# A change to a kernel

A Trainium2 kernel in raw Bass. Each change is traced through the code before it is run; then its result is given, and at the end why.

## The inputs

From the reference program:

~~~python
D_MODEL = 1024
BATCH = 1
SEQ = 512
DEPTH = 1
HGRN_HEADS = 4
HGRN_DK = 128
HGRN_DV = 128
HGRN_WIDTH = HGRN_HEADS * HGRN_DV
HGRN_CHUNK = 64
ATT_HEADS = 8
ATT_DH = 64
ATT_WIDTH = ATT_HEADS * ATT_DH
IDX_HEADS = 8
IDX_DIM = 64
TOPK_MAX = 256
Q_BLOCK = 128
N_BUCKETS = 32
MAX_DISTANCE = 128
MIX_WIDTH = HGRN_WIDTH + ATT_WIDTH
FFN_HIDDEN = -(-8 * D_MODEL // (3 * 256)) * 256
EPS = 1e-6
PROJ_SIZES = (HGRN_HEADS * HGRN_DK,
              HGRN_HEADS * HGRN_DK,
              HGRN_WIDTH,
              HGRN_WIDTH,
              ATT_WIDTH,
              ATT_WIDTH,
              ATT_WIDTH,
              IDX_HEADS * IDX_DIM,
              IDX_DIM,
              IDX_HEADS)
PROJ_TOTAL = sum(PROJ_SIZES)
PROJ_SPLITS = tuple(int(v) for v in np.cumsum(PROJ_SIZES)[:-1])
kernel_name = "hymba_hgrn2_dsa_sandwich_block"
_drawn_inputs = setup_inputs
def setup_inputs(seed: int = 0) -> dict:
    key = jax.random.key(seed)
    ks = jax.random.split(key, 14)
    f32 = jnp.float32
    n = lambda k, shape, s: jax.random.normal(k, shape, f32) * s
    return {
        "x": n(ks[0], (BATCH, SEQ, D_MODEL), 1.0),
        "w_in": n(ks[1], (DEPTH, D_MODEL, PROJ_TOTAL), D_MODEL ** -0.5),
        "lb_logits": n(ks[2], (DEPTH + 1, HGRN_HEADS * HGRN_DK), 0.5),
        "hgrn_gnorm": 1.0 + n(ks[3], (DEPTH, HGRN_DV), 0.1),
        "rel_bias": n(ks[4], (N_BUCKETS, ATT_HEADS), 0.5),
        "w_o": n(ks[5], (DEPTH, MIX_WIDTH, D_MODEL), MIX_WIDTH ** -0.5),
        "norm_pre_mix": 1.0 + n(ks[6], (DEPTH, D_MODEL), 0.1),
        "norm_post_mix": 1.0 + n(ks[7], (DEPTH, D_MODEL), 0.1),
        "norm_pre_ffn": 1.0 + n(ks[8], (DEPTH, D_MODEL), 0.1),
        "norm_post_ffn": 1.0 + n(ks[9], (DEPTH, D_MODEL), 0.1),
        "w_gate": n(ks[10], (DEPTH, D_MODEL, FFN_HIDDEN), D_MODEL ** -0.5),
        "w_up": n(ks[11], (DEPTH, D_MODEL, FFN_HIDDEN), D_MODEL ** -0.5),
        "w_down": n(ks[12], (DEPTH, FFN_HIDDEN, D_MODEL), FFN_HIDDEN ** -0.5),
    }
def setup_inputs(seed=0):
    import zlib
    import numpy as np
    out = dict(_drawn_inputs(seed))
    spreads = {}
    factors = {}
    for name, (base, spread) in spreads.items():
        noise = np.random.default_rng([zlib.crc32(name.encode()), seed]).standard_normal(out[name].shape)
        drawn = base * np.exp(spread * noise) if base else spread * noise
        out[name] = __import__('jax').numpy.asarray(drawn.astype(out[name].dtype))
    for name, factor in factors.items():
        out[name] = (out[name] * factor).astype(out[name].dtype)
    return out
~~~

## The kernel

This version passes the check below. Parts that the changes do not touch are left out, as marked.

~~~python
from contextlib import ExitStack
import numpy as np
import concourse.bass as bass
from concourse import mybir
P = 128
F32 = mybir.dt.float32
F32R = mybir.dt.float32r
U32 = mybir.dt.uint32
ALU = mybir.AluOpType
ACT = mybir.ActivationFunctionType
AX = mybir.AxisListType
HEADS_A, DK = 4, 128
HEADS_B, DH = 8, 64
# ... lines 14 to 26 left out
def hymba_layer(nc, x, w_in, lb_logits, hgrn_gnorm, rel_bias, w_o, norm_pre_mix, norm_post_mix,
                norm_pre_ffn, norm_post_ffn, w_gate, w_up, w_down, onehot, out):
    _, S, D = x.shape
    F = w_gate.shape[2]
    TB = S // P
    KT = D // P
    FT = F // P
    W = HEADS_A * DK
    TOP = min(TOPK_MAX, S // 4)
    assert (S, D, W, TB, KT, FT, TOP) == (512, 1024, 512, 4, 8, 22, 128)
    CH = KT * 256
    x_d, out_d = x[0], out[0]
    wi, wo, wg, wu, wd = w_in[0], w_o[0], w_gate[0], w_up[0], w_down[0]
    gscr = nc.dram_tensor("bias_by_distance", [HEADS_B, P, S + P], F32, kind="Internal").ap()
    SEG = {"f": W, "q": 0, "i": 2 * W, "g": 3 * W, "aq": 4 * W, "ak": 5 * W, "av": 6 * W, "iq": 7 * W}
    chunks = [("iq", 0), ("iq", 1), ("ikw", 0)]
    chunks += [(s, c) for s in ("f", "q", "i", "av", "g", "aq", "ak") for c in range(2)]
    J_WO = len(chunks)
    chunks += [("wo", c) for c in range(KT // 2)]
    J_FF = len(chunks)
    for c in range(FT // 2):
        chunks += [("gate", c), ("up", c)]
    J_DN = len(chunks)
    chunks += [("down", c) for c in range(FT // 2)]
    NCH = len(chunks)
    IKW = DH + HEADS_B
    groups = []
    for j in range(J_WO):
        for m in range(1 if chunks[j][0] == "ikw" else 2):
            groups.append((j, chunks[j][0], chunks[j][1], m))
    first_group = {}
    for g, (j, kind, c, m) in enumerate(groups):
        first_group.setdefault(kind, g)
    LEVELS = [64, 32, 16, 8, 4, 2, 1]
# ... lines 61 to 67 stand in the diff
    with ExitStack() as ctx:
        def sb(name, shape, dt=F32):
            return ctx.enter_context(nc.sbuf_tensor(name, shape, dt))
        def sem(name):
            return ctx.enter_context(nc.semaphore(name))
        PS = ctx.enter_context(nc.psum_tensor("PS", [P, 8, 512], F32))
        hT_hi = sb("hT_hi", [P, KT, S], F32R)
        hT_lo = sb("hT_lo", [P, KT, S], F32R)
        raw = sb("raw", [P, 2, CH])
        w_hi = sb("w_hi", [P, 2, CH], F32R)
        w_lo = sb("w_lo", [P, 2, CH], F32R)
        ident = sb("ident", [P, P])
        lmask = sb("lmask", [P, len(LEVELS), 64])
        M0 = sb("M0", [P, P])
        iw = sb("iw", [P, TB, HEADS_B])
        ss = sb("ss", [P, 40])
        ms = sb("ms", [P, 40])
        rstd = sb("rstd", [P, 40])
# ... lines 86 to 91 left out
        mx = sb("mx", [P, UNITS])
        nm = sb("nm", [P, UNITS])
        sm = sb("sm", [P, UNITS])
        rs = sb("rs", [P, UNITS])
        N1, N2 = FT * 2 * S, 7936
# ... lines 97 to 99 left out
        with ExitStack() as low:
            low.enter_context(nc.sbuf_tensor("A1_front", [P, 6144], F32))
            QK = low.enter_context(nc.sbuf_tensor("QK", [P, 3, HEADS_B, S], F32R))
        ff = sb("ff", [P, FT, 2, S], F32R)
        A2 = sb("A2", [P, N2])
        def a1(o, n):
            return A1[:, o:o + n]
        QS, QX, KS = QK[:, 0], QK[:, 1], QK[:, 2]
        gT, ya, av = a1(0, 2048), a1(2048, 2048), a1(4096, 2048)
        gain_in, iwT = a1(4096, 1024), a1(5120, 512)
        V = a1(6144, 2048)
        Z = [a1(8192, 2048), a1(10240, 2048)]
        Sd = a1(12288, 2048).rearrange("p (c n) -> p c n", c=TB)
        So = a1(14336, 3072).rearrange("p (i n) -> p i n", i=len(PAIRS))
        UX, LX = a1(17408, 512), a1(17920, 512)
        xin = a1(18432, 4096).rearrange("p (t d) -> p t d", t=TB)
        rl = [a1(18432, 512), a1(18944, 512)]
# ... lines 117 to 122 stand in the diff
        bT = A2[:, 4096:6144]
        oh_sb, tab, g_sb = A2[0:N_BUCKETS, 4096:4736], A2[0:N_BUCKETS, 4736:4744], A2[0:HEADS_B, 4768:5408]
        gain_mid = A2[:, 4096:6144].rearrange("p (a d) -> p a d", a=2)
        sig = [A2[:, 4096:4608], A2[:, 4608:5120]]
        fraw = [A2[:, 5120:5632], A2[:, 5632:6144]]
        SC = {1: A2[:, 6144:6400], 2: A2[:, 6400:6784], 3: A2[:, 6784:7296]}
        gain_out = A2[:, 6144:7168]
        Bh = A2[:, 0:4096].rearrange("p (h c) -> p h c", h=HEADS_B)
        junk = a1(18432, 1024)
# ... lines 132 to 137 left out
        STACKED = [g for g in range(len(groups)) if groups[g][1] in ("iq", "ikw", "aq", "ak")]
        s_rows = sem("row_chunk_used")
        s_ss = sem("sumsq_ready")
        s_rs = sem("rstd_ready")
        s_pool = sem("pool_chain")
        s_dve = sem("dve_chain")
# ... lines 144 to 179 left out
        s_ya = sem("hgrn_o_sbuf")
        s_yn = sem("hgrn_y_normed")
        s_yt = sem("hgrn_yT_psum")
        s_yg = sem("hgrn_yT_gated")
        s_bm = sem("bias_mask")
# ... lines 185 to 199 stand in the diff
        s_fr = sem("ff_raw_ready")
        s_fhi = sem("ff_hi_ready")
        s_flo = sem("ff_lo_ready")
        s_go = sem("gain_out_landed")
        s_dn = sem("down_psum")
        s_fin = sem("final_ready")
# ... lines 206 to 211 stand in the diff
        for t in range(2, TB):
            NORMS += [("mix", t), ("ffn", t - 1)]
# ... lines 214 to 219 stand in the diff
            elif j < J_FF:
                eng.wait_ge(*((s_wo, TB) if j == J_FF - 1 else (s_rows, j - J_WO + 1)))
            elif j < J_DN:
                eng.wait_ge(s_gu, 2 * (j - J_FF + 1))
            else:
                eng.wait_ge(s_rows, KT // 2 - 1 + j - J_DN + 1)
        def raw_src(j):
            kind, c = chunks[j]
            if kind == "ikw":
                return wi[:, 8 * W:8 * W + IKW].rearrange("(k p) n -> p k n", p=P)
# ... lines 230 to 235 left out
        def slot(t, j):
            kind = chunks[j][0]
            if kind == "ikw":
                return t[:, j % 2, 0:KT * IKW].rearrange("p (k n) -> p k n", k=KT)
            return t[:, j % 2, :].rearrange("p (k n) -> p k n", k=2 if kind in ("wo", "down") else KT)
# ... lines 241 to 245 left out
        def _(sp):
            for t in range(TB):
                sp.dma_start(xin[:, t, :], x_d[t * P:(t + 1) * P, :]).then_inc(s_x[t], 16)
                if t == 0:
                    sp.dma_start(gain_in, norm_pre_mix[0, :].partition_broadcast(P)).then_inc(s_gin, 16)
            for j in range(NCH):
                if j >= 2:
# ... lines 253 to 261 stand in the diff
            def link(ins):
                n_chain[0] += 1
                ins.then_inc(s_pool, 1)
                pool.wait_ge(s_pool, n_chain[0])
            def inv_root(col, n, width):
                link(pool.tensor_scalar(ms[:, col:col + n], ss[:, col:col + n], 1.0 / width, EPS, ALU.mult, ALU.add))
                pool.tensor_tensor(rstd[:, col:col + n], ms[:, col:col + n], mhalf[:, 0:n], ALU.pow).then_inc(s_rs, 1)
            link(pool.memset(ident[:, :], 0.0))
            pool.affine_select(out=ident[:, :], in_=ident[:, :], compare_op=ALU.not_equal, fill=1.0, base=0,
                               pattern=[[-1, P]], channel_multiplier=1).then_inc(s_const, 1)
            link(pool.memset(mhalf[:, :], -0.5))
            for t in range(TB):
                pool.wait_ge(s_ss, norm("in", t))
                inv_root(t, 1, D)
            link(pool.memset(lmask[:, :, :], 1.0))
            for l, z in enumerate(LEVELS):
                v = lmask[:, l, :].rearrange("p (n z) -> p n z", z=z)
                link(pool.affine_select(out=v, in_=v, compare_op=ALU.is_ge, fill=0.0, base=0,
                                        pattern=[[-2 * z, 64 // z], [0, z]], channel_multiplier=1))
                link(pool.affine_select(out=v, in_=v, compare_op=ALU.is_ge, fill=0.0, base=z - 1,
                                        pattern=[[2 * z, 64 // z], [0, z]], channel_multiplier=-1))
            link(pool.memset(M0[:, :], 0.0))
# ... lines 284 to 287 left out
            link(pool.memset(Z[1], 1.0))
# ... lines 289 to 295 left out
            for l, z in enumerate(LEVELS):
# ... lines 297 to 300 left out
                edge = b4[:, :, 0, z - 1:z].to_broadcast([P, S * HEADS_A // (2 * z), z])
# ... lines 302 to 305 left out
            end = b3[:, :, P - 1:P].to_broadcast([P, HEADS_A * TB, P])
# ... lines 307 to 315 left out
            for a, gain in enumerate((norm_post_mix, norm_pre_ffn)):
                pool.dma_start(gain_mid[:, a, :], gain[0, :].partition_broadcast(P)).then_inc(s_mid, 16)
            pool.wait_ge(s_ss, norm("hgrn", 0))
            inv_root(16, 16, DK)
            pool.wait_ge(s_bh, 16 * HEADS_B)
            for u in range(UNITS):
                b, h = divmod(u, HEADS_B)
# ... lines 323 to 325 left out
                if u >= 2:
                    pool.wait_ge(s_nm, u - 1)
                M = M0[:, :] if b == 0 else SC[b]
                pool.tensor_tensor(BM[u % 2][:, 0:n], Bh[:, h, (TB - 1 - b) * P:S], M, ALU.add).then_inc(s_bm, 1)
            pool.wait_ge(s_bm, UNITS)
            for t in range(TB):
                pool.dma_start(x2[:, t, :], x_d[t * P:(t + 1) * P, :]).then_inc(s_mid, 16)
            for k in range(TB + 1):
                if k < TB:
                    pool.wait_ge(s_ss, norm("mix", k))
                    inv_root(4 + k, 1, D)
                if k >= 1:
                    pool.wait_ge(s_ss, norm("ffn", k - 1))
                    inv_root(8 + k - 1, 1, D)
            pool.dma_start(gain_out, norm_post_ffn[0, :].partition_broadcast(P)).then_inc(s_go, 16)
            for t in range(TB):
                pool.wait_ge(s_ss, norm("out", t))
                inv_root(12 + t, 1, D)
        @block.scalar
        def _(act):
            def split(j):
                act.wait_ge(s_raw[j % 2], 16 * (j // 2 + 1))
                if j >= 2:
                    used(act, j - 2)
                act.activation(slot(w_hi, j), slot(raw, j), ACT.Copy).then_inc(s_hi, 1)
            def turn_hi(n, banks, t):
                act.wait_ge(s_hps, n + 1)
                act.activation(hT_hi[:, :, t * P:(t + 1) * P],
                               PS[:, banks:banks + 2, :].rearrange("p a (k t) -> p (a k) t", t=P),
                               ACT.Copy).then_inc(s_hhi, 1)
# ... lines 356 to 359 left out
            for t in range(TB):
                act.wait_ge(s_x[t], 16)
                if t:
                    act.wait_ge(s_ss, t)
                act.activation(ya[:, 0:D], xin[:, t, :], ACT.Square, accum_out=ss[:, t:t + 1]).then_inc(s_ss, 1)
            act.wait_ge(s_gps, 1)
            act.activation(g_sb[:, 0:S], PS[0:HEADS_B, 0, :], ACT.Copy)
            act.activation(g_sb[:, S:S + P], PS[0:HEADS_B, 1, 0:P], ACT.Copy).then_inc(s_gsb, 1)
            act.wait_ge(s_lbm, 1)
            act.activation(lbw[:, 1:3, :], lbt[:, :, :], ACT.Exp).then_inc(s_lbe, 1)
            for t in range(TB):
# ... lines 371 to 376 stand in the diff
                j, kind, c, m = groups[g]
                act.wait_ge(s_proj, g + 1)
                ps = PS[:, g % 4, :]
                done = s_ev[g % 4]
                h = 2 * c + m
                if kind in ("iq", "aq"):
                    if kind == "aq":
                        act.wait_ge(s_o, TB)
                    for e in range(2):
                        scale = DH ** -0.5 if kind == "aq" else 1.0
                        act.activation(QS[0:DH, 2 * h + e, :], ps[e * DH:(e + 1) * DH, :], ACT.Copy, scale=scale)
                        o = act.activation(QX[DH:P, 2 * h + e, :], ps[e * DH:(e + 1) * DH, :], ACT.Copy, scale=scale)
                    o.then_inc(s_sth, 1)
                elif kind == "ak":
                    for e in range(2):
                        o = act.activation(KS[0:DH, 2 * h + e, :], ps[e * DH:(e + 1) * DH, :], ACT.Copy)
                    o.then_inc(s_sth, 1)
                elif kind == "ikw":
                    act.wait_ge(s_hx, TB)
                    act.activation(KS[0:DH, 0, :], ps[0:DH, :], ACT.Copy)
                    act.activation(iwT[DH:IKW, :], ps[DH:IKW, :], ACT.Copy).then_inc(s_sth, 1)
                elif kind == "f":
                    if g == first_group["f"]:
                        act.wait_ge(s_gst, 16)
                    act.activation(hb(kT, h), ps, ACT.Sigmoid).then_inc(done, 1)
                elif kind in ("q", "g"):
                    act.activation(hb(qT if kind == "q" else gT, h), ps, ACT.Sigmoid).then_inc(s_sig, 1)
                else:
                    dst = (V if kind == "i" else av).rearrange("p (t n) -> p t n", t=TB)
                    act.activation(dst[:, 2 * m:2 * m + 2, c * 256:(c + 1) * 256],
                                   ps.rearrange("p (t n) -> p t n", t=2), ACT.Copy).then_inc(done, 1)
            def level_exp(l):
                act.wait_ge(s_D, l + 1)
                act.activation(Z[l % 2], Z[l % 2], ACT.Exp).then_inc(s_E, 1)
# ... lines 411 to 419 stand in the diff
                        act.wait_ge(s_dot, u + 1)
                        if u >= 2:
                            act.wait_ge(s_sc, u - 1)
                        act.activation(rl[u % 2][:, 0:n], PS[:, 4 + u % 2, 0:n], ACT.Relu).then_inc(s_rl, 1)
                if g == first_group["q"] - 1:
                    act.wait_ge(s_f, 1)
                    act.activation(Z[0], bT, ACT.Ln).then_inc(s_ln, 1)
                if g == G_DIAG:
# ... lines 428 to 433 left out
                if g == G_OFF:
                    for i in range(len(PAIRS)):
                        act.wait_ge(s_off, i + 1)
                        act.activation(So[:, i, :], PS[:, 4 + i % 4, :], ACT.Copy).then_inc(s_ofs, 1)
                if g == G_YNORM:
                    act.wait_ge(s_ya, TB)
                    for i in range(16):
                        if i == 8:
                            o.then_inc(s_half, 1)
                            act.wait_ge(s_half, 1)
# ... lines 444 to 474 stand in the diff
            split(J_WO + 4)
            for k in range(TB + 2):
                if k < TB:
                    act.wait_ge(s_wo, k + 1)
                    act.wait_ge(s_ss, norm("mix", k) - 1)
                    act.activation(junk, PS[:, 2 * k:2 * k + 2, :].rearrange("p a n -> p (a n)"),
                                   ACT.Square, accum_out=ss[:, 4 + k:5 + k]).then_inc(s_ss, 1)
                if 1 <= k <= TB:
                    act.wait_ge(s_x2, k)
                    act.wait_ge(s_ss, norm("ffn", k - 1) - 1)
                    act.activation(junk, x2[:, k - 1, :], ACT.Square, accum_out=ss[:, 7 + k:8 + k]).then_inc(s_ss, 1)
                if k >= 2:
                    turn_hi(TB + k - 2, 2 * (k - 2), k - 2)
            split(J_FF + 1)
            for i in range(FT // 2):
                split(J_FF + 2 * i + 2)
                for f in (2 * i, 2 * i + 1):
                    act.wait_ge(s_gu, 2 * (f // 2) * 2 + (f % 2) + 1)
                    if f >= 2:
                        act.wait_ge(s_fr, f - 1)
                    act.activation(sig[f % 2], PS[:, f % 2, :], ACT.Sigmoid).then_inc(s_fs, 1)
                act.wait_ge(s_fr, 2 * i + 1)
                act.activation(ff[:, 2 * i, 0, :], fraw[0], ACT.Copy).then_inc(s_fhi, 1)
                split(J_FF + 2 * i + 3)
                act.wait_ge(s_fr, 2 * i + 2)
                act.activation(ff[:, 2 * i + 1, 0, :], fraw[1], ACT.Copy).then_inc(s_fhi, 1)
            for j in range(J_DN + 2, NCH):
                split(j)
            for t in range(TB):
                act.wait_ge(s_dn, t + 1)
                act.wait_ge(s_ss, norm("out", t) - 1)
                act.activation(raw[:, t % 2, 0:D], PS[:, 2 * t:2 * t + 2, :].rearrange("p a n -> p (a n)"),
                               ACT.Square, accum_out=ss[:, 12 + t:13 + t]).then_inc(s_ss, 1)
        @block.vector
        def _(dve):
            n_chain = [0]
            def link(ins):
                n_chain[0] += 1
                ins.then_inc(s_dve, 1)
                dve.wait_ge(s_dve, n_chain[0])
            def split(j):
                dve.wait_ge(s_hi, j + 1)
                dve.tensor_tensor(slot(w_lo, j), slot(raw, j), slot(w_hi, j).bitcast(F32),
                                  ALU.subtract).then_inc(s_lo, 1)
            def turn_lo(n, banks, t):
                dve.wait_ge(s_hhi, n + 1)
                dve.tensor_tensor(hT_lo[:, :, t * P:(t + 1) * P],
# ... lines 522 to 524 left out
            link(dve.tensor_tensor(lbw[:, 0, :], lbt[:, 0, :], lbt[:, 1, :], ALU.max))
# ... lines 526 to 529 left out
            for t in range(TB):
                dve.wait_ge(s_rs, norm("in", t))
                dve.scalar_tensor_tensor(out=xin[:, t, :], in0=xin[:, t, :], scalar=rstd[:, t:t + 1], in1=gain_in,
                                         op0=ALU.mult, op1=ALU.mult).then_inc(s_hx, 1)
                if t >= 1:
                    turn_lo(t - 1, TURN_BANK[t - 1], t - 1)
# ... lines 536 to 541 stand in the diff
            link(dve.tensor_tensor(lbw[:, 4, :], lbw[:, 1, :], lbw[:, 3, :], ALU.mult))
            link(dve.tensor_scalar(lbw[:, 5, :], lbw[:, 4, :], -1.0, 1.0, ALU.mult, ALU.add))
            def silu_mul(g):
                j, kind, c, m = groups[g]
                n_sig = g - first_group["q"] if kind == "q" else g - first_group["g"] + 4
                dve.wait_ge(s_sig, n_sig + 1)
                dst = hb(qT if kind == "q" else gT, 2 * c + m)
                dve.tensor_tensor(dst, PS[:, g % 4, :], dst, ALU.mult).then_inc(s_ev[g % 4], 1)
            def topk_round(r):
# ... lines 551 to 553 left out
                link(dve.max(top8[:, :], SC[b]))
                link(dve.match_replace(SC[b], top8[:, :], SC[b], TAKEN))
                if k == 15:
                    dve.tensor_scalar(SC[b], SC[b], 0.5 * (FUTURE + TAKEN), CLOSED, ALU.is_gt,
                                      ALU.mult).then_inc(s_mask, 1)
            rounds = iter(range(48))
            def topk_rounds(n):
                for _, r in zip(range(n), rounds):
                    topk_round(r)
            def merge(l):
# ... lines 564 to 566 left out
                for c in range(TB):
# ... lines 568 to 571 left out
                    m = m.unsqueeze(1).to_broadcast([P, HEADS_A, 64 // z, z])
                    dve.copy_predicated(v, m, s).then_inc(s_ma, 1)
            def chunk_ends():
                dve.wait_ge(s_E, len(LEVELS) + 1)
                link(dve.tensor_tensor(Z[1], Z[1], qT, ALU.mult))
                dve.wait_ge(s_E, len(LEVELS) + 2)
                link(dve.tensor_tensor(Z[0], Z[0], kT, ALU.mult))
                dve.wait_ge(s_eb, 1)
                for h in range(HEADS_A):
                    dve.tensor_scalar(UX[:, h * P:(h + 1) * P], hb(Z[1], h)[:, 3 * P:4 * P], eB[:, h, 2:3], None,
                                      ALU.mult)
                    o = dve.tensor_scalar(LX[:, h * P:(h + 1) * P], hb(Z[0], h)[:, 0:P], eB[:, h, 1:2], None,
                                          ALU.mult)
# ... lines 585 to 592 left out
            def y_norm():
                dve.wait_ge(s_rs, norm("hgrn", 0))
                v = ya.rearrange("p (n d) -> p n d", d=DK)
                dve.tensor_tensor(v, v, rstd[:, 16:32].unsqueeze(2).to_broadcast([P, 16, DK]),
                                  ALU.mult).then_inc(s_yn, 1)
            def y_gate():
                for h in range(HEADS_A):
                    evacuated(dve, first_group["g"] + h)
                for t in range(TB):
                    dve.wait_ge(s_yt, t + 1)
                    v = gT.rearrange("p (h t) -> p h t", t=S)[:, :, t * P:(t + 1) * P]
                    dve.scalar_tensor_tensor(out=v, in0=PS[:, 4 + t, :].rearrange("p (h t) -> p h t", t=P),
                                             scalar=gn[:, 0:1], in1=v, op0=ALU.mult, op1=ALU.mult).then_inc(s_yg, 1)
            def stack_lo(g):
                j, kind, c, m = groups[g]
# ... lines 608 to 610 left out
                scale = DH ** -0.5 if kind == "aq" else 1.0
                for e in range(1 if kind == "ikw" else 2):
                    p, i = ps[e * DH:(e + 1) * DH, :], 0 if kind == "ikw" else 2 * h + e
                    if kind in ("iq", "aq"):
                        hi = (QX[DH:P, i, :] if e else QS[0:DH, i, :]).bitcast(F32)
                        outs = (QS[DH:P, i, :], QX[0:DH, i, :])
                    else:
                        hi, outs = KS[0:DH, i, :].bitcast(F32), (KS[DH:P, i, :],)
                    for t in outs:
                        o = dve.scalar_tensor_tensor(out=t, in0=p, scalar=scale, in1=hi, op0=ALU.mult,
                                                     op1=ALU.subtract)
                o.then_inc(s_ev[g % 4], 1)
            def evac(g):
                if g in STACKED:
                    stack_lo(g)
                elif groups[g][1] in ("q", "g"):
                    silu_mul(g)
            def level_operands(l):
                z = LEVELS[l]
                dve.wait_ge(s_E, l + 1)
                if l == 0:
                    for h in range(HEADS_A):
                        evacuated(dve, first_group["q"] + h)
                z4 = upper(Z[l % 2], z)
                dve.tensor_tensor(z4[:, :, 1, :], z4[:, :, 1, :], upper(qT, z)[:, :, 1, :], ALU.mult)
                dve.tensor_tensor(z4[:, :, 0, :], z4[:, :, 0, :], upper(kT, z)[:, :, 0, :],
                                  ALU.mult).then_inc(s_Z, 1)
            for g, (j, kind, _, m) in enumerate(groups):
                if g in LEVEL_AT:
# ... lines 640 to 648 stand in the diff
                                      HEADS_B ** -0.5 * DH ** -0.5, None, ALU.mult).then_inc(s_iws, 1)
                    dve.wait_ge(s_iws, 1)
                    for u in range(24):
                        b, h = u // 8 + 1, u % 8
                        n = (b + 1) * P
                        dve.wait_ge(s_rl, u + 1)
                        if h == 0:
                            o = dve.tensor_scalar(SC[b], rl[u % 2][:, 0:n], iw[:, b, h:h + 1], None, ALU.mult)
                        else:
                            dve.wait_ge(s_sc, u)
                            o = dve.scalar_tensor_tensor(out=SC[b], in0=rl[u % 2][:, 0:n], scalar=iw[:, b, h:h + 1],
                                                         in1=SC[b], op0=ALU.mult, op1=ALU.add)
                        o.then_inc(s_sc, 1)
                elif g == first_group["q"] - 1:
                    for h in range(HEADS_A):
                        evacuated(dve, first_group["f"] + h)
                        o = dve.tensor_scalar(hb(bT, h), hb(kT, h), lbw[:, 5, h:h + 1], lbw[:, 4, h:h + 1],
                                              ALU.mult, ALU.add)
                    link(o)
                    dve.tensor_scalar(kT, bT, -1.0, 1.0, ALU.mult, ALU.add).then_inc(s_f, 1)
                elif g == first_group["q"] + 1:
                    dve.wait_ge(s_ln, 1)
# ... lines 671 to 677 stand in the diff
                    merge(LEVEL_AT[g])
                elif g == G_DIAG:
                    diagonal()
                elif g == G_REC:
                    for c in range(TB):
                        dve.wait_ge(s_o, c + 1)
                        dve.tensor_copy(ya[:, c * W:(c + 1) * W], PS[:, 4 + c, :]).then_inc(s_ya, 1)
                elif g == G_YNORM + 1:
                    y_norm()
# ... lines 687 to 702 stand in the diff
                    dve.wait_ge(s_bm, i + 1)
                    if i >= 4:
                        dve.wait_ge(s_ptp, i - 3)
# ... lines 706 to 722 stand in the diff
            split(J_WO + 4)
# ... lines 724 to 738 stand in the diff
                    dve.scalar_tensor_tensor(out=scr[(k - 1) % 2], in0=x2[:, k - 1, :], scalar=rstd[:, 7 + k:8 + k],
                                             in1=gain_mid[:, 1, :], op0=ALU.mult, op1=ALU.mult).then_inc(s_hx, 1)
                if k >= 2:
                    turn_lo(TB + k - 2, 2 * (k - 2), k - 2)
            split(J_FF + 1)
            def ff_mul(f):
                dve.wait_ge(s_fs, f + 1)
                link(dve.tensor_tensor(sig[f % 2], PS[:, f % 2, :], sig[f % 2], ALU.mult))
# ... lines 747 to 749 left out
                dve.tensor_tensor(fraw[f % 2], PS[:, 2 + f % 2, :], sig[f % 2], ALU.mult).then_inc(s_fr, 1)
# ... lines 751 to 754 left out
            for i in range(FT // 2):
                split(J_FF + 2 * i + 2)
                ff_mul(2 * i)
                ff_lo(2 * i)
                ff_mul(2 * i + 1)
                split(J_FF + 2 * i + 3)
                ff_lo(2 * i + 1)
            for j in range(J_DN + 2, NCH):
# ... lines 763 to 774 stand in the diff
                for n, (a, b) in enumerate(((0, 1), (1, 0), (0, 0))):
                    o = pe.matmul(out, lhs[a], rhs[b], start=(first and n == 0), stop=(last and n == 2))
                return o
            def weights(j):
                return slot(w_hi, j), slot(w_lo, j)
            def feature_group(w, m, M, bank, lo, hi, done):
                for k in range(KT):
                    o = passes(k, [x[:, k, m * M:(m + 1) * M] for x in w],
                               [hT[:, k, lo:hi] for hT in (hT_hi, hT_lo)], PS[0:M, bank, lo:hi],
                               k == 0, k == KT - 1)
                if done is not None:
                    o.then_inc(done, 1)
            def project(g):
                j, kind, _, m = groups[g]
# ... lines 789 to 792 left out
                if kind in ("i", "av"):
                    for tt in range(2):
                        t = 2 * m + tt
                        for k in range(KT):
                            o = passes(k, [hT[:, k, t * P:(t + 1) * P] for hT in (hT_hi, hT_lo)],
                                       [x[:, k, :] for x in w], PS[:, g % 4, tt * 256:(tt + 1) * 256],
                                       k == 0, k == KT - 1)
                    o.then_inc(s_proj, 1)
                else:
                    feature_group(w, m, IKW if kind == "ikw" else P, g % 4, 0, S, s_proj)
            def turn(src, bank):
                for k in range(KT):
                    o = pe.transpose(PS[:, bank + k // 4, (k % 4) * P:(k % 4 + 1) * P],
                                     src[:, k * P:(k + 1) * P], ident[:, :])
# ... lines 807 to 810 left out
            def indexer_dots():
                evacuated(pe, first_group["ikw"])
                for t in range(TB):
                    o = pe.transpose(PS[:, 6, t * HEADS_B:(t + 1) * HEADS_B], iwT[DH:IKW, t * P:(t + 1) * P],
                                     ident[DH:IKW, DH:IKW])
                o.then_inc(s_iwp, 1)
                for g in range(4):
                    evacuated(pe, first_group["iq"] + g)
# ... lines 819 to 848 left out
            def recurrence_out():
                pe.wait_ge(s_ofs, len(PAIRS))
                pe.wait_ge(s_ma, 4 * (len(LEVELS) + 1))
                for g in range(4):
                    evacuated(pe, first_group["i"] + g)
                for c in range(TB):
                    for h in range(HEADS_A):
                        for s in range(c + 1):
                            S_t = Sd[:, c, :] if s == c else So[:, PAIRS.index((c, s)), :]
                            o = pe.matmul(PS[:, 4 + c, h * P:(h + 1) * P], S_t[:, h * P:(h + 1) * P],
                                          V[:, s * W + h * DK:s * W + (h + 1) * DK], start=(s == 0), stop=(s == c))
                    o.then_inc(s_o, 1)
            def turn_y():
                pe.wait_ge(s_yn, 1)
                for t in range(TB):
                    for h in range(HEADS_A):
                        o = pe.transpose(PS[:, 4 + t, h * P:(h + 1) * P],
                                         ya[:, t * W + h * DK:t * W + (h + 1) * DK], ident[:, :])
                    o.then_inc(s_yt, 1)
            pe.wait_ge(s_small, 64)
            pe.matmul(PS[0:HEADS_B, 0, :], tab, oh_sb[:, 0:S], start=True, stop=True)
            pe.matmul(PS[0:HEADS_B, 1, 0:P], tab, oh_sb[:, S:S + P], start=True, stop=True).then_inc(s_gps, 1)
# ... lines 871 to 883 left out
            for g in range(2, len(groups)):
                project(g)
                if g == first_group["ikw"]:
# ... lines 887 to 889 left out
                elif g == G_DIAG:
                    level(len(LEVELS))
                elif g == G_OFF:
                    between_chunks()
                elif g == G_REC:
                    recurrence_out()
                elif g == G_YTURN:
# ... lines 897 to 934 stand in the diff
                            o = passes(k, [x[:, t * P:(t + 1) * P] for x in acts(k)],
                                       [x[:, kk, half * 512:(half + 1) * 512] for x in w],
                                       PS[:, 2 * t + half, :], first and kk == 0, last and kk == 1)
                    if last:
# ... lines 939 to 949 stand in the diff
                    pe.wait_ge(s_lo, J_FF + 1)
                    for m in range(2):
                        feature_group(weights(J_FF), m, P, m, 0, S // 2, None)
                pe.wait_ge(s_hx, TB + t + 1)
                turn(scr[t % 2], 2 * t)
            pe.wait_ge(s_hlo, 2 * TB)
            for j in range(J_FF, J_DN):
                c, up = divmod(j - J_FF, 2)
                pe.wait_ge(s_lo, j + 1)
                for m in range(2):
                    if c >= 1:
                        pe.wait_ge(s_fr, 2 * (c - 1) + m + 1)
                    feature_group(weights(j), m, P, 2 * up + m, S // 2 if j == J_FF else 0, S, s_gu)
            for c in range(FT // 2):
# ... lines 964 to 970 stand in the diff
_OUTS = [((1, 512, 1024), 'float32')]
def kernel(**inputs):
    import numpy as _np
    import concourse.bacc as _bacc
# ... lines 975 to 993 left out
~~~

## The check

Each version is built for the chip and then run in the instruction-level simulator with its race detector on. The run must end, and the outputs must be finite and agree with the reference within bounds. A version can fail by a data race, a semaphore race, a deadlock, NaN or inf, wrong values, a read of memory that it has not written, or a refusal by the build. The simulator fills memory that was never written with NaN and refuses most reads of bytes that still belong to an earlier tile. The race detector takes semaphore waits and drains, with what follows from them, as order. Queue order serves between TensorE's matmuls and transposes, except in the row-tile case below; on another engine it does not order a compute instruction's write after an earlier compute instruction's read, whatever the distance. It also counts as data races, when nothing orders them, two engines on one PSUM bank and 32-partition quadrant, reads included; two matmuls from different row tiles of one tiling mode into one bank and quadrant; and two Pool instructions in which different Q7 cores both read or both write the same 16 partitions, the cores being counted from each operand's start partition. A wait on an engine's compute instruction covers its earlier compute instructions. Most reads of SBUF or PSUM bytes last written under another tensor's name are refused, padding included.

## Change 1, to the kernel above

~~~diff
--- before.py
+++ after.py
@@ -61,7 +61,7 @@
     G_L0 = first_group["i"]
     LEVEL_AT = {G_L0 + l: l for l in range(len(LEVELS))}
     G_DIAG = G_L0 + len(LEVELS)
-    G_ENDS, G_OFF, G_REC, G_YNORM, G_YTURN, G_YGATE = (G_DIAG + n for n in (1, 2, 3, 5, 7, 8))
+    G_ENDS, G_OFF, G_REC, G_YNORM, G_YTURN, G_YGATE = (G_DIAG + n for n in (1, 2, 3, 5, 9, 10))
     PAIRS = [(c, s) for c in range(TB) for s in range(c)]
     UNITS = TB * HEADS_B
     TURN_BANK = (4, 6, 2, 4)
@@ -117,6 +117,7 @@
         BM = [a1(18432 + 512 * i, 512) for i in range(2)]
         Pb = [a1(19456 + 512 * i, 512) for i in range(4)]
         PT = [a1(21504 + 512 * i, 512) for i in range(2)]
+        yb = [a1(2048, 512), a1(2560, 512)]
         scr = [a1(6144, 1024), a1(7168, 1024)]
         qT, kT = A2[:, 0:2048], A2[:, 2048:4096]
         x2 = A2[:, 0:4096].rearrange("p (t d) -> p t d", t=TB)
@@ -185,15 +186,15 @@
         s_qk = sem("logits_psum")
         s_nm = sem("neg_max")
         s_ex = sem("exp_done")
-        s_pn = sem("probs_normed")
         s_ptp = sem("probsT_psum")
-        s_pts = sem("probsT_sbuf")
+        s_pts = [sem("probsT_sbuf_even"), sem("probsT_sbuf_odd")]
         s_pv = sem("pv_done")
+        s_yb = sem("attention_y_normed")
+        s_ybt = sem("attention_yT_psum")
         s_yhi = sem("yT_hi_ready")
         s_ylo = sem("yT_lo_ready")
         s_mid = sem("x_and_gains_landed")
         s_wo = sem("mix_out_psum")
-        s_pa = sem("mix_out_read")
         s_x2 = sem("x2_ready")
         s_gu = sem("gate_up_psum")
         s_fs = sem("gate_sigmoid")
@@ -206,6 +207,8 @@
         s_out = sem("out_stored")
         def hb(t, h):
             return t[:, h * S:(h + 1) * S]
+        def last_of_chunk(g):
+            return g + 1 == len(groups) or groups[g + 1][0] != groups[g][0]
         def evacuated(eng, g):
             eng.wait_ge(s_ev[g % 4], g // 4 + 1)
         NORMS = [("in", t) for t in range(TB)] + [("hgrn", 0), ("mix", 0), ("mix", 1), ("ffn", 0)]
@@ -214,6 +217,12 @@
         NORMS += [("ffn", TB - 1)] + [("out", t) for t in range(TB)]
         def norm(kind, t):
             return NORMS.index((kind, t)) + 1
+        def turned_to_sbuf(eng, u, copy):
+            n = (u // 8 + 1) * P
+            eng.wait_ge(s_ptp, u + 1)
+            if u >= 2:
+                eng.wait_ge(s_pv, u - 1)
+            copy(PT[u % 2][:, 0:n], PS[:, 2 + u % 2, 0:n]).then_inc(s_pts[u % 2], 1)
         def used(eng, j):
             if j < J_WO:
                 eng.wait_ge(s_proj, sum(g[0] <= j for g in groups))
@@ -253,9 +262,11 @@
                     sp.wait_ge(s_lo, j - 1)
                 sp.dma_start(slot(raw, j), raw_src(j)).then_inc(s_raw[j % 2], 16)
             for t in range(TB):
-                sp.wait_ge(s_fin, t + 1)
-                sp.dma_start(out_d[t * P:(t + 1) * P, :], x2[:, t, :]).then_inc(s_out, 16)
-            sp.wait_ge(s_out, 16 * TB)
+                for half in range(2):
+                    c = slice(half * 512, (half + 1) * 512)
+                    sp.wait_ge(s_fin, 2 * t + half + 1)
+                    sp.dma_start(out_d[t * P:(t + 1) * P, c], x2[:, t, c]).then_inc(s_out, 16)
+            sp.wait_ge(s_out, 16 * 2 * TB)
         @block.gpsimd
         def _(pool):
             n_chain = [0]
@@ -371,6 +382,7 @@
                 turn_hi(t, TURN_BANK[t], t)
                 if t == 0:
                     split(0)
+            split(1)
             act.wait_ge(s_gsb, 1)
             act.dma_start(gscr, g_sb.unsqueeze(1).to_broadcast([HEADS_B, P, S + P])).then_inc(s_gst, 16)
             def evac(g):
@@ -411,9 +423,9 @@
             for g, (j, kind, c, m) in enumerate(groups):
                 if g in LEVEL_AT:
                     level_exp(LEVEL_AT[g])
-                if m == 0:
-                    split(j + 1)
                 evac(g)
+                if last_of_chunk(g) and j + 2 <= J_WO:
+                    split(j + 2)
                 if kind == "ikw":
                     for u in range(24):
                         n = (u // 8 + 2) * P
@@ -444,31 +456,28 @@
                         o = act.activation(junk[:, i % 8 * DK:(i % 8 + 1) * DK], ya[:, i * DK:(i + 1) * DK],
                                            ACT.Square, accum_out=ss[:, 16 + i:17 + i])
                     o.then_inc(s_ss, 1)
-            split(J_WO + 1)
             def y_hi_a():
                 act.wait_ge(s_yg, TB)
                 used(act, J_WO - 1)
                 act.activation(hT_hi[:, 0:4, :], gT.rearrange("p (h t) -> p h t", t=S), ACT.Copy).then_inc(s_yhi, 1)
             def y_hi_b(b):
-                act.wait_ge(s_pv, 8 * b + 8)
+                act.wait_ge(s_ybt, b + 1)
                 act.activation(hT_hi[:, 4:8, b * P:(b + 1) * P],
-                               PS[:, 4 + b, :].rearrange("p (k t) -> p k t", t=P), ACT.Copy).then_inc(s_yhi, 1)
-            y_hi_a()
-            for i in range(UNITS + 4):
+                               PS[:, 6 + b % 2, :].rearrange("p (k t) -> p k t", t=P), ACT.Copy).then_inc(s_yhi, 1)
+            for i in range(UNITS + 3):
                 if i < UNITS:
                     n = (i // 8 + 1) * P
                     act.wait_ge(s_nm, i + 1)
                     act.activation(Pb[i % 4][:, 0:n], Pb[i % 4][:, 0:n], ACT.Exp, bias=nm[:, i:i + 1],
                                    accum_out=sm[:, i:i + 1]).then_inc(s_ex, 1)
-                if 3 <= i < UNITS + 3:
-                    u = i - 3
-                    n = (u // 8 + 1) * P
-                    act.wait_ge(s_ptp, u + 1)
-                    if u >= 2:
-                        act.wait_ge(s_pv, u - 1)
-                    act.activation(PT[u % 2][:, 0:n], PS[:, 2 + u % 2, 0:n], ACT.Copy).then_inc(s_pts, 1)
-                if i >= 12 and (i - 12) % 8 == 0 and (i - 12) // 8 < TB - 1:
-                    y_hi_b((i - 12) // 8)
+                if i % 2 == 0 and 2 <= i < UNITS + 2:
+                    turned_to_sbuf(act, i - 2, lambda o, p: act.activation(o, p, ACT.Copy))
+                if i == 2:
+                    y_hi_a()
+                if i == 7:
+                    split(J_WO + 1)
+                if i >= 13 and (i - 13) % 8 == 0:
+                    y_hi_b((i - 13) // 8)
             y_hi_b(TB - 1)
             split(J_WO + 2)
             split(J_WO + 3)
@@ -536,6 +545,7 @@
                 if t == 1:
                     split(0)
             turn_lo(TB - 1, TURN_BANK[TB - 1], TB - 1)
+            split(1)
             dve.wait_ge(s_lbe, 1)
             link(dve.tensor_tensor(lbw[:, 3, :], lbw[:, 1, :], lbw[:, 2, :], ALU.add))
             link(dve.reciprocal(lbw[:, 3, :], lbw[:, 3, :]))
@@ -640,9 +650,11 @@
                     level_operands(LEVEL_AT[g])
                 if g == G_ENDS:
                     chunk_ends()
-                if m == 0:
-                    split(j + 1)
                 evac(g)
+                if g > first_group["ikw"]:
+                    topk_rounds(1)
+                if last_of_chunk(g) and j + 2 <= J_WO:
+                    split(j + 2)
                 if kind == "ikw":
                     dve.wait_ge(s_iwp, 1)
                     dve.tensor_scalar(iw[:, :, :], PS[:, 6, 0:TB * HEADS_B].rearrange("p (t h) -> p t h", t=TB),
@@ -671,7 +683,7 @@
                     dve.wait_ge(s_rst, 1)
                     dve.tensor_tensor_scan(bT, Z[1], Z[0], 0.0, ALU.mult, ALU.add).then_inc(s_b, 1)
                 if g > first_group["ikw"]:
-                    topk_rounds(2)
+                    topk_rounds(1)
                 if g in LEVEL_AT:
                     if g == G_L0:
                         dve.wait_ge(s_const, 3)
@@ -687,16 +699,26 @@
                 elif g == G_YGATE:
                     y_gate()
             topk_rounds(48)
-            split(J_WO + 1)
             def y_lo_a():
                 dve.wait_ge(s_yhi, 1)
                 dve.tensor_tensor(hT_lo[:, 0:4, :], gT.rearrange("p (h t) -> p h t", t=S),
                                   hT_hi[:, 0:4, :].bitcast(F32), ALU.subtract).then_inc(s_ylo, 1)
             def y_lo_b(b):
                 dve.wait_ge(s_yhi, b + 2)
-                dve.tensor_tensor(hT_lo[:, 4:8, b * P:(b + 1) * P], PS[:, 4 + b, :].rearrange("p (k t) -> p k t", t=P),
+                dve.tensor_tensor(hT_lo[:, 4:8, b * P:(b + 1) * P],
+                                  PS[:, 6 + b % 2, :].rearrange("p (k t) -> p k t", t=P),
                                   hT_hi[:, 4:8, b * P:(b + 1) * P].bitcast(F32), ALU.subtract).then_inc(s_ylo, 1)
-            for i in range(UNITS + 4):
+            def y_norm_b(b):
+                u = slice(8 * b, 8 * b + 8)
+                dve.wait_ge(s_ex, 8 * b + 8)
+                link(dve.reciprocal(rs[:, u], sm[:, u]))
+                dve.wait_ge(s_pv, 8 * b + 8)
+                if b >= 2:
+                    dve.wait_ge(s_ybt, b - 1)
+                dve.tensor_tensor(yb[b % 2].rearrange("p (h d) -> p h d", d=DH),
+                                  PS[:, 4 + b % 2, :].rearrange("p (h d) -> p h d", d=DH),
+                                  rs[:, u].unsqueeze(2).to_broadcast([P, HEADS_B, DH]), ALU.mult).then_inc(s_yb, 1)
+            for i in range(UNITS + 3):
                 if i < UNITS:
                     n = (i // 8 + 1) * P
                     dve.wait_ge(s_qk, i + 1)
@@ -706,17 +728,17 @@
                     link(dve.tensor_tensor_reduce(Pb[i % 4][:, 0:n], PS[:, i % 2, 0:n], BM[i % 2][:, 0:n], 1.0,
                                                   -3.4e38, ALU.add, ALU.max, mx[:, i:i + 1]))
                     dve.tensor_scalar(nm[:, i:i + 1], mx[:, i:i + 1], -1.0, None, ALU.mult).then_inc(s_nm, 1)
-                if 1 <= i <= UNITS:
-                    u = i - 1
-                    n = (u // 8 + 1) * P
-                    dve.wait_ge(s_ex, u + 1)
-                    link(dve.reciprocal(rs[:, u:u + 1], sm[:, u:u + 1]))
-                    dve.tensor_scalar(Pb[u % 4][:, 0:n], Pb[u % 4][:, 0:n], rs[:, u:u + 1], None,
-                                      ALU.mult).then_inc(s_pn, 1)
-                if i == 1:
+                if i % 2 == 1 and 2 <= i < UNITS + 2:
+                    turned_to_sbuf(dve, i - 2, dve.tensor_copy)
+                if i == 4:
                     y_lo_a()
-                if i >= 12 and (i - 12) % 8 == 0 and (i - 12) // 8 < TB - 1:
-                    y_lo_b((i - 12) // 8)
+                if i == 8:
+                    split(J_WO + 1)
+                if i >= 11 and (i - 11) % 8 == 0 and (i - 11) // 8 < TB - 1:
+                    y_norm_b((i - 11) // 8)
+                if i >= 13 and (i - 13) % 8 == 0:
+                    y_lo_b((i - 13) // 8)
+            y_norm_b(TB - 1)
             y_lo_b(TB - 1)
             split(J_WO + 2)
             split(J_WO + 3)
@@ -724,15 +746,14 @@
             dve.wait_ge(s_mid, 16 * 6)
             for k in range(TB + 2):
                 if k < TB:
-                    dve.wait_ge(s_rs, norm("mix", k))
+                    dve.wait_ge(s_wo, k + 1)
                     if k >= 2:
                         dve.wait_ge(s_hps, TB + k - 1)
-                    o = dve.scalar_tensor_tensor(out=scr[k % 2], in0=PS[:, 2 * k:2 * k + 2, :].rearrange("p a n -> p (a n)"),
-                                                 scalar=rstd[:, 4 + k:5 + k], in1=gain_mid[:, 0, :],
-                                                 op0=ALU.mult, op1=ALU.mult)
-                    o.then_inc(s_pa, 1)
-                    dve.wait_ge(s_pa, k + 1)
-                    dve.tensor_tensor(x2[:, k, :], x2[:, k, :], scr[k % 2], ALU.add).then_inc(s_x2, 1)
+                    link(dve.tensor_tensor(scr[k % 2], PS[:, 2 * k:2 * k + 2, :].rearrange("p a n -> p (a n)"),
+                                           gain_mid[:, 0, :], ALU.mult))
+                    dve.wait_ge(s_rs, norm("mix", k))
+                    dve.scalar_tensor_tensor(out=x2[:, k, :], in0=scr[k % 2], scalar=rstd[:, 4 + k:5 + k],
+                                             in1=x2[:, k, :], op0=ALU.mult, op1=ALU.add).then_inc(s_x2, 1)
                 if 1 <= k <= TB:
                     dve.wait_ge(s_rs, norm("ffn", k - 1))
                     dve.wait_ge(s_x2, k)
@@ -763,12 +784,14 @@
                 split(j)
             dve.wait_ge(s_go, 16)
             for t in range(TB):
+                dve.wait_ge(s_dn, t + 1)
+                o = raw[:, t % 2, D:2 * D]
+                link(dve.tensor_tensor(o, PS[:, 2 * t:2 * t + 2, :].rearrange("p a n -> p (a n)"), gain_out, ALU.mult))
                 dve.wait_ge(s_rs, norm("out", t))
-                o = raw[:, t % 2, D:2 * D]
-                link(dve.scalar_tensor_tensor(out=o, in0=PS[:, 2 * t:2 * t + 2, :].rearrange("p a n -> p (a n)"),
-                                              scalar=rstd[:, 12 + t:13 + t], in1=gain_out,
-                                              op0=ALU.mult, op1=ALU.mult))
-                dve.tensor_tensor(x2[:, t, :], x2[:, t, :], o, ALU.add).then_inc(s_fin, 1)
+                for half in range(2):
+                    c = slice(half * 512, (half + 1) * 512)
+                    dve.scalar_tensor_tensor(out=x2[:, t, c], in0=o[:, c], scalar=rstd[:, 12 + t:13 + t],
+                                             in1=x2[:, t, c], op0=ALU.mult, op1=ALU.add).then_inc(s_fin, 1)
         @block.tensor
         def _(pe):
             def passes(k, lhs, rhs, out, first, last):
@@ -897,38 +920,47 @@
                     turn_y()
             for g in range(first_group["av"], len(groups)):
                 evacuated(pe, g)
-            for i in range(UNITS + 4):
+            def turn_y_b(b):
+                pe.wait_ge(s_yb, b + 1)
+                if b >= 2:
+                    pe.wait_ge(s_ylo, b)
+                for k in range(4):
+                    o = pe.transpose(PS[:, 6 + b % 2, k * P:(k + 1) * P], yb[b % 2][:, k * P:(k + 1) * P], ident[:, :])
+                o.then_inc(s_ybt, 1)
+            for i in range(UNITS + 3):
                 if i < UNITS:
                     b, h = divmod(i, HEADS_B)
                     if i >= 2:
                         pe.wait_ge(s_nm, i - 1)
                     stacked_dots(PS[:, i % 2, 0:(b + 1) * P], b, h, h).then_inc(s_qk, 1)
-                if 3 <= i < UNITS + 3:
-                    u = i - 3
-                    pe.wait_ge(s_pn, u + 1)
+                if 2 <= i < UNITS + 2:
+                    u = i - 2
+                    pe.wait_ge(s_ex, u + 1)
                     if u >= 2:
-                        pe.wait_ge(s_pts, u - 1)
+                        pe.wait_ge(s_pts[u % 2], u // 2)
                     for s in range(u // HEADS_B + 1):
                         o = pe.transpose(PS[:, 2 + u % 2, s * P:(s + 1) * P], Pb[u % 4][:, s * P:(s + 1) * P],
                                          ident[:, :])
                     o.then_inc(s_ptp, 1)
-                if i >= 4:
-                    u = i - 4
+                if i >= 3:
+                    u = i - 3
                     b, h = divmod(u, HEADS_B)
-                    r = (h % 2) * DH
-                    pe.wait_ge(s_pts, u + 1)
+                    pe.wait_ge(s_pts[u % 2], u // 2 + 1)
                     if u == 0:
                         pe.wait_ge(s_yg, TB)
+                    if h == 0 and b >= 2:
+                        pe.wait_ge(s_yb, b - 1)
                     for s in range(b + 1):
-                        o = pe.matmul(PS[r:r + DH, 4 + b, (h // 2) * P:(h // 2 + 1) * P],
-                                      av[:, s * W + h * DH:s * W + (h + 1) * DH], PT[u % 2][:, s * P:(s + 1) * P],
-                                      start=(s == 0), stop=(s == b))
+                        o = pe.matmul(PS[:, 4 + b % 2, h * DH:(h + 1) * DH], PT[u % 2][:, s * P:(s + 1) * P],
+                                      av[:, s * W + h * DH:s * W + (h + 1) * DH], start=(s == 0), stop=(s == b))
                     o.then_inc(s_pv, 1)
-            def rows(j, k0, acts, order, first, last, done, low_banks=None):
+                if i >= 12 and (i - 12) % 8 == 0 and (i - 12) // 8 < TB - 1:
+                    turn_y_b((i - 12) // 8)
+            def rows(j, k0, acts, order, first, last, done, before=None):
                 w = weights(j)
                 for t in order:
-                    if low_banks and t == 0:
-                        pe.wait_ge(*low_banks)
+                    if before and t in before:
+                        before[t]()
                     for kk in range(2):
                         k = k0 + kk
                         for half in range(2):
@@ -939,11 +971,13 @@
                         o.then_inc(done, 1)
                 if not last:
                     o.then_inc(s_rows, 1)
-            pe.wait_ge(s_ylo, TB + 1)
+            pe.wait_ge(s_ylo, 1)
             for c in range(KT // 2):
                 pe.wait_ge(s_lo, J_WO + c + 1)
+                before = {0: lambda: pe.wait_ge(s_nm, UNITS), 1: lambda: pe.wait_ge(s_pts[1], UNITS // 2),
+                          2: lambda: turn_y_b(TB - 1), 3: lambda: pe.wait_ge(s_ylo, TB + 1)} if c == 0 else None
                 rows(J_WO + c, 2 * c, lambda k: (hT_hi[:, k, :], hT_lo[:, k, :]), range(TB), c == 0,
-                     c == KT // 2 - 1, s_wo)
+                     c == KT // 2 - 1, s_wo, before)
             for t in range(TB):
                 if t == 2:
                     pe.wait_ge(s_hlo, TB + 2)
@@ -964,7 +998,7 @@
                 pe.wait_ge(s_lo, J_DN + c + 1)
                 pe.wait_ge(s_flo, 2 * c + 2)
                 rows(J_DN + c, 2 * c, lambda k: (ff[:, k, 0, :], ff[:, k, 1, :]), (2, 3, 0, 1) if c == 0 else range(TB),
-                     c == 0, c == FT // 2 - 1, s_dn, (s_fr, FT) if c == 0 else None)
+                     c == 0, c == FT // 2 - 1, s_dn, {0: lambda: pe.wait_ge(s_fr, FT)} if c == 0 else None)
     return nc
 _INS = ['x', 'w_in', 'lb_logits', 'hgrn_gnorm', 'rel_bias', 'w_o', 'norm_pre_mix', 'norm_post_mix',
         'norm_pre_ffn', 'norm_post_ffn', 'w_gate', 'w_up', 'w_down']
~~~

### Trace

1. Hunks in order.
 - G_YTURN and G_YGATE move from +7/+8 to +9/+10.
 - yb at A1 2048..3072 is new. s_pn and s_pa go; s_pts becomes a pair; s_yb and s_ybt are new.
 - `last_of_chunk` and `turned_to_sbuf` (banks 2, 3 to PT) are new.
 - SP stores out in halves, with s_fin counted to 8.
 - ACT: `split(1)` moves to the prologue, `split(j + 2)` comes after evac, PT copies are kept for even u, and y_hi_b reads bank 6+b%2.
 - DVE: the same splits, top-k split 1+1, odd PT copies, `y_norm_b`, and y_lo_b from bank 6+b%2.
 - DVE mix tail: a gain multiply after s_wo, then an rstd multiply-add.
 - DVE output tail: the same after s_dn, in two halves.
 - PE: PV product flipped into bank 4+b%2, `turn_y_b`, and `before` hooks in `rows`.

2. Group numbers: iq 0-3, ikw 4, f 5-8, q 9-12, i 13-16, av 17-20, g 21-24, aq 25-28, ak 29-32. So G_DIAG=20, G_REC=23, G_YNORM=25, G_YTURN=29, G_YGATE=30. y_norm runs on DVE at 26 and increments s_yn, and PE's turn_y at 29 waits for it. y_gate at 30 waits s_yt. Both new indices are below 33 and in the right order.

3. Do the splits still come in time? Chunk 1 is split in the prologue. After g=1, split(2) needs `used(act, 0)`, s_proj >= 2, which g=0,1 supply. The raw load for chunk 2 needs s_lo >= 1. After ikw (chunk 2), split(4) needs s_proj >= 5 and the load needs s_lo >= 3; both hold. The last in-loop split is J_WO, after chunk J_WO-2. J_WO+1 comes at i=7 on ACT and i=8 on DVE. No cycle appears.

4. Top-k gets one round after evac and one later: still 2 per group, 28 groups, 48 rounds. The opening lines of `topk_round` are left out.

5. Attention pipeline, first trips. PE at i=2 transposes u=0 after s_ex 1 into bank 2, and ACT copies it at i=2 after s_ptp 1. At i=3, u=1 goes through bank 3 and DVE, and PV u=0 waits `s_pts[0]` >= 1. For u=2, the transpose waits s_pts[0] >= 1, so the bank 2 read is done. PT[0] rewriting for u=2 waits s_pv >= 1. Pb[i%4] at i=4 waits s_ptp >= 1, the transpose of u=0. These close.

6. Middle trip. PV u=7 is at PE i=10; DVE at i=11 runs y_norm_b(0) with s_ex 8 and s_pv 8, reading bank 4 while PE writes bank 5 for b=1. PE at i=12 waits s_yb 1 and transposes yb[0] into bank 6. ACT at i=13 reads bank 6 after s_ybt 1, and DVE reads it after `s_yhi, b + 2`. For u=16, PE waits `s_yb, b - 1` = 1 before bank 4 again. turn_y_b(2) waits s_ylo 2, which is y_lo_a plus y_lo_b(0). y_norm_b(2) waits s_ybt 1 before it rewrites yb[0].

7. Is yb safe over ya? turn_y's reads of ya precede the PV matmuls on PE, and s_pv is waited before yb is written. Both use the A1 name. The PV shapes fit: PT [keys,128 queries] stationary, av [keys,64] moving, output [128,64]; dividing by sm per query row is then right. `start` reopens a bank only after the previous head's group has closed, which loses no sum.

8. Last trip and wo rows. t=0 uses banks 0,1 after s_nm 32. t=1 uses banks 2,3 after s_pts[1] 16; PV u=30 already waited s_pts[0] 16. t=2 runs turn_y_b(3), whose s_yb 4 covers DVE's reads of banks 4,5. t=3 waits s_ylo 5, covering banks 6,7. Columns 4:8 of hT are used only from c=2, later still. Ordered.

9. Mix tail. The removed wait is `dve.wait_ge(s_rs, norm("mix", k))` before the PSUM read. That wait had followed ACT's Square through s_ss and Pool. Now DVE does `dve.wait_ge(s_wo, k + 1)` then `link(dve.tensor_tensor(scr[k % 2], PS[:, 2 * k:2 * k + 2, :]`. ACT does `act.wait_ge(s_wo, k + 1)`, `act.wait_ge(s_ss, norm("mix", k) - 1)` and Square over the same PS[:, 2k:2k+2]. Does anything order the two at k=0? norm("mix",0)=6, so ACT wants s_ss >= 5, the hgrn statistic, long since done. Before its loop DVE waits s_hi for split(J_WO+4), which ACT issues before its Square, and s_mid, which are DMAs. DVE's increment from the multiply goes to s_dve, which ACT does not wait on here. Nothing orders the two accesses in either direction.

10. Both read banks 0,1 on all four quadrants. The Trainium skill's PSUM page counts a ScalarE read with a VectorE read on one bank and quadrant as a collision, and the check counts reads too. The later `dve.wait_ge(s_rs, norm("mix", k))` stands after the read, so it does not help.

11. The scr reuse itself closes: `dve.wait_ge(s_x2, k)` covers the multiply-add's read before the ffn write, and s_hps covers the PE turn.

12. Output tail has the same shape: DVE reads PS[2t:2t+2] after `s_dn, t + 1`, while ACT squares those banks after the same s_dn. Also unordered. raw's upper half at t=2 is protected by the s_dve wait on t=1's multiply, which covers t=0's readers. s_fin reaches 8 and s_out 128, matching SP's counts.

13. Ranking: the attention rewrite traces clean in the printed lines. The first fault is the unordered ACT/DVE read of banks 0,1 at k=0 of the mix tail, repeated in the output tail. It needs no particular schedule to be unordered. The forecast is a data race of the PSUM bank kind.

Verdict before the run: it fails with a data race (chance of passing: 4 in 100).

### Result

The version failed with a data race.

~~~text
PsumBankConflict: PSUM bank conflict (core 0): Activation READ(PS) and the earlier DVE READ(PS) both use PSUM bank 0, partitions 0-31, and nothing orders them: the earlier instruction is DVE instruction #407 and engine Activation is only synchronized with DVE instructions through #405.
Prior Instruction I-1939 : DVE TensorTensor wait:S[mix_out_psum]>=1 out=[dt.float32@A1_set+6144:[[22528, 128], [1, 1024]]] in=[dt.float32@PS_set:[[4096, 128], [1, 1024]], dt.float32@A2_set+4096:[[7936, 128], [1, 1024]]] op=AluOpType.mult  update:S[dve_chain]++1
Current Instruction I-860 : ACT Activation wait:S[sumsq_ready]>=5 out=[dt.float32@A1_set+18432:[[22528, 128], [1, 1024]], dt.float32@ss_set+4:[[40, 128], [1, 1]]] in=[dt.float32@PS_set:[[4096, 128], [1, 1024]], 0, 1, 0] func=ActivationFunctionType.Square  update:S[sumsq_ready]++1
~~~

## Trying a fix

Step 9 found it, and step 12 its twin in the output tail: DVE #407 is the `gain_mid` multiply at `mix_out_psum` >= 1, I-860 the Square at `sumsq_ready` >= 5, both reading bank 0. Waiting on the Square's own count restores the order without bringing back the `rstd` wait.

~~~diff
--- before.py
+++ after.py
@@ -747,5 +747,5 @@
             for k in range(TB + 2):
                 if k < TB:
-                    dve.wait_ge(s_wo, k + 1)
+                    dve.wait_ge(s_ss, norm("mix", k))
                     if k >= 2:
                         dve.wait_ge(s_hps, TB + k - 1)
@@ -785,5 +785,5 @@
             dve.wait_ge(s_go, 16)
             for t in range(TB):
-                dve.wait_ge(s_dn, t + 1)
+                dve.wait_ge(s_ss, norm("out", t))
                 o = raw[:, t % 2, D:2 * D]
                 link(dve.tensor_tensor(o, PS[:, 2 * t:2 * t + 2, :].rearrange("p a n -> p (a n)"), gain_out, ALU.mult))
~~~

Each Square follows ACT's wait on `s_wo` or `s_dn`, so its `s_ss` count gives DVE both the matmul results and sole use of the banks. No cycle arises: the old kernel waited there on `s_rs`, which comes after the same `s_ss` count. The linked multiply still protects `scr` and `raw`. The remaining risk is a hidden fault in the later, not yet checked halves of the output tail; it looks small. Chance of passing: 93 in 100.

The patched version passed the check.

The passing run confirms the cure: each Square and the multiply after it now have the order that the check asks for. The run was not on a chip. The patch gives up DVE's multiply beside ACT's Square, an overlap the check forbids, and keeps the multiply free of Pool's `rstd`. The output tail's edit was not run alone, so its need rests on the code.

## Why change 1 failed

The rule is the checker's: two engines on one PSUM bank and quadrant race where nothing orders them, reads included; the Trainium skill's PSUM page agrees. Before the change, DVE's wait on Pool's count placed its read after ACT's.

A chip would be harmed if the reads overlap, which nothing in the changed code prevents (not run on a chip): that page reports ScalarE-read with VectorE-read raising `PSUM_COLLISION` (status 1004) and mostly wrong data.

The trace in hindsight. Steps 9 and 10 decided it, and they hold. Step 4 rests partly on the left-out opening of `topk_round`. The patched version settles that the attention rewrite, which it keeps, was not a fault for this check. Step 12's output tail was mended in the same patch; no run shows it failing by itself.

To carry over. When a change moves a semaphore wait below a PSUM access, list what the wait ordered besides its value: here the rstd wait also kept DVE's read after ACT's read of the same banks, and two engines' unordered reads of one bank and quadrant are a race as well.
